# A change to a kernel

A Trainium2 kernel in raw Bass. Each change is traced through the code before it is run; then its result is given, and at the end why.

## The inputs

From the reference program:

~~~python
D_MODEL = 1024
BATCH = 1
SEQ = 256
DEPTH = 2
N_MEM = 256
EPS = 1e-6
MOBA_HEADS = 8
MOBA_HEAD_DIM = 64
MOBA_BLOCK = 256
MOBA_TOPK = 3
MOBA_Q_CHUNK = 64
A_WIDTH = MOBA_HEADS * MOBA_HEAD_DIM
POOL_WINDOWS = (2, 4, 8, 16)
POOL_GROUP = 128
POOL_WIDTH = POOL_GROUP * len(POOL_WINDOWS)
EV_IN = 3 * A_WIDTH + POOL_WIDTH
EV_MIX = A_WIDTH + POOL_WIDTH
SGU_GROUPS = 4
SGU_GROUP = 128
SGU_CHUNK = 128
SGU_WIDTH = SGU_GROUPS * SGU_GROUP
DN_HEADS = 4
DN_HEAD_DIM = 128
DN_WIDTH = DN_HEADS * DN_HEAD_DIM
DN_CONV = 4
DN_CHUNK = 64
OD_SPLITS = [2 * SGU_WIDTH, 2 * SGU_WIDTH + 3 * DN_WIDTH,
             2 * SGU_WIDTH + 4 * DN_WIDTH, 2 * SGU_WIDTH + 4 * DN_WIDTH + DN_HEADS]
OD_IN = 2 * SGU_WIDTH + 4 * DN_WIDTH + 2 * DN_HEADS
OD_MIX = SGU_WIDTH + DN_WIDTH
XATTN_HEADS = 4
XATTN_HEAD_DIM = D_MODEL // XATTN_HEADS
D_FF = 256 * ((8 * D_MODEL // 3 + 255) // 256)
FFN_CONV = 3
N_EVEN = (DEPTH + 1) // 2
N_ODD = DEPTH // 2
RET_HEADS = 4
RET_DK = 256
NSA_HD = 64
def setup_inputs(seed=0):
    out = dict(first_inputs(seed))
    for name, value in second_inputs(seed + 1).items():
        if name != "x":
            out[name + "_2"] = value
    return out
def setup_inputs(seed=0):
    import zlib
    import numpy as np
    out = dict(_drawn_inputs(seed))
    spreads = {}
    factors = {'mem_norm': 8.0,
     'norm_xattn': 8.0,
     'sgu_ln_g': 8.0,
     'sgu_ln_b': 8.0,
     'sgu_b': 6.03,
     'dn_norm_g': 6.533,
     'norm_mix_g_2': 5.153,
     'cmp_pos_k_2': 8.0,
     'cmp_pos_v_2': 8.0,
     'norm_ffn_g_2': 5.214,
     'norm_final_g_2': 5.466}
    for name, (base, spread) in spreads.items():
        noise = np.random.default_rng([zlib.crc32(name.encode()), seed]).standard_normal(out[name].shape)
        drawn = base * np.exp(spread * noise) if base else spread * noise
        out[name] = __import__('jax').numpy.asarray(drawn.astype(out[name].dtype))
    for name, factor in factors.items():
        out[name] = (out[name] * factor).astype(out[name].dtype)
    return out
~~~

## The kernel

This version passes the check below. Parts that the changes do not touch are left out, as marked.

~~~python
from contextlib import ExitStack
import math
import numpy as np
import concourse.bass as bass
from concourse import mybir
F32 = mybir.dt.float32
F32R = mybir.dt.float32r
ALU = mybir.AluOpType
ACT = mybir.ActivationFunctionType
AX = mybir.AxisListType
P = 128
SEQ = 256
TT = SEQ // P
D = 1024
KT = D // P
# ... lines 16 to 23 left out
D_FF = 2816
FF_UNITS = D_FF // 256
FF_TILES = D_FF // P
DOWN_UNITS = (FF_TILES + 3) // 4
RET_HEADS, RET_DV = 4, 512
NSA_HEADS, NSA_GROUPS, NSA_HD = 16, 2, 64
CMP_LEN, CMP_STRIDE = 32, 16
N_CMP = (SEQ - CMP_LEN) // CMP_STRIDE + 1
BUCKETS = 32
RING = 2
UNIT = 4096
PIECE = 512
PIECES = UNIT // PIECE
REGION = 23300
HIDDEN_AT = 8384
HELD = 4
# ... lines 40 to 44 left out
    at, table = 0, {}
# ... lines 46 to 49 left out
def constants():
# ... lines 51 to 79 left out
    bucket = np.where(dist < 0, BUCKETS, np.where(dist < 16, dist, np.minimum(large, BUCKETS - 1)))
# ... lines 81 to 84 left out
    same = (i[:, None] // DN_CHUNK) == (i[None, :] // DN_CHUNK)
# ... lines 86 to 97 left out
    at, table, parts = 0, {}, []
    for name, a in c.items():
        a = np.asarray(a, np.float32)
        table[name] = (at, a.shape[1])
        parts.append(a)
# ... lines 103 to 108 stand in the diff
class Banks:
    def __init__(self, full, empty):
# ... lines 111 to 113 left out
    def take(self, pe, key, b):
        n = self.used[b]
        assert key not in self.uses, key
# ... lines 117 to 133 left out
    def after(self, name, i=0):
        return self.sem, i * len(self.names) + self.names.index(name) + 1
def build(nc, I, consts, out):
    ctx = ExitStack()
    with ctx:
# ... lines 139 to 145 left out
        x_hi = sb("x_hi", [P, KT, SEQ], F32R)
        x_lo = sb("x_lo", [P, KT, SEQ], F32R)
        w_hi = sb("w_hi", [P, HELD, PIECE], F32R)
        w_lo = sb("w_lo", [P, HELD, PIECE], F32R)
        xs = sb("xs", [P, TT, D])
        E = sb("E", [P, 4, 512])
        PT = sb("PT", [P, 2, 512])
# ... lines 153 to 155 left out
        rel = sb("rel", [BUCKETS + 1, NSA_HEADS])
# ... lines 157 to 208 left out
        i_mem, _ = at(o - TT * D, TT, D)
        i_rows, o = at(a1, N_ROWS_PAD // P, P)
# ... lines 211 to 217 left out
        f_y = []
# ... lines 219 to 244 left out
        bias, o = at(0, NSA_HEADS, 384)
        c_decay, o = at(o, RET_HEADS, 384)
        c_cos, o = at(o, SEQ)
        c_sin, o = at(o, SEQ)
        c_cmp, o = at(o, TT, N_CMP)
# ... lines 250 to 286 left out
        onehot = [E[:, 0, :], E[:, 1, :]]
        gain_row = xnT[:, 0:4, :].rearrange("p a b -> p (a b)")
        bank = [ctx.enter_context(nc.psum_tensor(f"bank{b}", [P, 512], F32)) for b in range(8)]
# ... lines 290 to 293 left out
        w_hi_ready = sem("w_hi_ready")
        w_lo_ready = sem("w_lo_ready")
# ... lines 296 to 300 left out
        first_loads = sem("first_loads")
        x_loads = sem("x_loads")
        mem_loads = sem("mem_loads")
        const_loads = sem("const_loads")
        params_loaded = sem("params_loaded")
        bias_loads = sem("bias_loads")
        gain_loads = sem("gain_loads")
        table_saved = sem("table_saved")
        block2_loads = sem("block2_loads")
# ... lines 310 to 317 left out
        zero_ready = sem("zero_ready")
# ... lines 319 to 322 left out
        ff_conv = sem("ff_conv")
        ff_act = sem("ff_act")
# ... lines 325 to 359 left out
        for L in range(2):
# ... lines 361 to 463 left out
        def gains(key):
# ... lines 465 to 468 left out
            r0 = ROWS[name][0] + 8 * (L % 2)
            return lambda k: vecs[:, r0 + k:r0 + k + 1]
# ... lines 471 to 475 left out
        DV = Steps(dn_dve, ["conv0", "conv1", "conv2", "vn", "squares", "shifted", "g", "logs", "diag_a", "diag_b",
                            "shift_a", "shift_b", "A", "QK"] + [f"T{v}" for v in range(6)]
                   + [f"{s}{c}" for c in range(4) for s in ("vnew", "state")] + ["osq", "d_out"])
        DP = Steps(dn_pool, ["zero_xp", "zero_vn", "B0", "B1", "B2", "B3", "B4", "B5", "orstd"])
# ... lines 480 to 486 stand in the diff
                self.key, self.seq, self.at, self.kw = key, seq, ring_at, kw
        def causal_block1():
            out = []
            for a in range(A_HEADS):
                out.append(Head(("A", a), a, a, cross=False, n_exp=a,
                                q=lambda t, a=a: e_qT[:, a // 2, t * P:(t + 1) * P],
                                k=lambda n, a=a: e_kz[:, a, 0:n], bias=c_causal, gate=None,
# ... lines 494 to 503 left out
        def nsa_heads(i):
            out = []
            for a in range(NSA_HEADS):
                for b, (kk, vv) in enumerate(((n_ks, n_vs), (n_kw, n_vw))):
                    g, par, n = a // 8, a % 2, 2 * a + b
                    out.append(Head(("N", i, n), 16 + i * 32 + n, n, cross=False, n_exp=8 + i * 32 + n,
                                    q=lambda t, a=a: n_qT[:, a // 2, t * P:(t + 1) * P],
                                    k=lambda m, kk=kk, g=g, par=par: kk[:, 2 * g + par, 0:m],
                                    bias=bias[:, a, :], gate=lambda t, a=a, b=b: n_gate[:, t, 3 * a + 1 + b:3 * a + 2 + b],
# ... lines 513 to 520 left out
        def _(pe):
# ... lines 522 to 524 left out
            x_parts = (x_hi, x_lo)
# ... lines 526 to 529 left out
            def turn_h(key, n):
                for half_key in before_norm(key)[n] if key != "0m" else []:
                    B.wait_emptied(pe, half_key)
                for k in range(4 * n, 4 * n + 4):
                    b = 4 + k % 4
                    B.take(pe, (key, "hT", k), b)
                    for t in range(TT):
                        m = tr(bank[b][:, t * P:(t + 1) * P], h[:, t, k * P:(k + 1) * P], ident[:, :])
                    m.then_inc(full[b], 1)
            def spread_rstd(key):
                pe.wait_ge(rstd_ready, RMS.index(key) + 1)
                B.take(pe, (key, "R"), 7)
# ... lines 542 to 548 stand in the diff
                    b = b0 + c // 2
                    open_bank = c % 2 == 0 and kh == 0
                    if open_bank:
                        B.take(pe, (name, c // 2), b)
                    if open_bank and name in AFTER_NORM:
# ... lines 554 to 559 stand in the diff
                    for k in range(4):
                        if c == 0 and key:
                            x_ready(key, 4 * kh + k)
                        start = kh == 0 and k == 0 and name not in AFTER_NORM
                        stop = kh == 1 and k == 3 and (c % 2 == 1 or name not in AFTER_NORM)
                        m = mm(out_, view(w_hi)[:, k, :], x_hi[:, 4 * kh + k, :], start=start, stop=False)
                        if k == 0:
                            m.then_inc(piece_started, 1)
                        mm(out_, view(w_hi)[:, k, :], x_lo[:, 4 * kh + k, :], start=False, stop=False)
                        m = mm(out_, view(w_lo)[:, k, :], x_hi[:, 4 * kh + k, :], start=False, stop=stop)
                    if c % 2 and kh:
                        m.then_inc(full[b], 1)
            def split_token_major(name, x_hi, x_lo, key=None, second_half=None, after=None):
# ... lines 573 to 619 left out
            def channel_major(name, xT, tiles=4, width=512, finish=True, **kw):
                if name in SPLIT:
                    return split_channel_major(name, *xT, **kw)
                s, b0 = unit_at(name)
                w = ring[:, s, 0:KT * width].rearrange("p (k n) -> p k n", k=KT)
                for q in range(-(-tiles // 2)):
                    B.take(pe, (name, q), b0 + q)
                    for c in range(2 * q, min(2 * q + 2, tiles)):
                        for k in range(KT):
                            m = mm(bank[b0 + q][:, (c % 2) * SEQ:(c % 2 + 1) * SEQ], w[:, k, c * P:(c + 1) * P],
                                   xT[:, k, :], start=k == 0, stop=k == KT - 1)
                    m.then_inc(full[b0 + q], 1)
                if finish:
                    unit_done()
# ... lines 634 to 691 left out
            def values(hd):
# ... lines 693 to 713 left out
                mm(bank[7][:, c:c + SEQ], kw["v"](0), pt[:, 0:SEQ], start=first, stop=False)
                m = mm(bank[7][:, c + P:c + SEQ], kw["v"](1), pt[:, SEQ:384], start=False, stop=kw["last"])
# ... lines 716 to 721 stand in the diff
                tr(bank[r][:, 0:m], i_rows[0:m, r, :], ident[0:m, 0:m]).then_inc(full[r], 1)
            def cross(L):
                pe.wait_ge(mem_split, L + 1)
                channel_major(f"{L}xkv0", (mem_hi, mem_lo))
                turn_h(f"{L}x", 0)
                channel_major(f"{L}xkv1", (mem_hi, mem_lo))
                turn_h(f"{L}x", 1)
                for j in range(2, 4):
                    token_major(f"{L}xkv{j}", (mem_hi, mem_lo))
                spread_rstd(f"{L}x")
                channel_major(f"{L}xq0", x_parts, key=f"{L}x")
                channel_major(f"{L}xq1", x_parts)
# ... lines 734 to 741 left out
                key = f"{L}f"
                token_major(f"{L}xo0", x_parts)
# ... lines 744 to 751 stand in the diff
                    pe.wait_ge(ff_h, L * FF_UNITS + min(2 * (u + 1), FF_UNITS))
                def first_half():
                    if L < 3:
                        turn_h(f"{L + 1}m", 0)
# ... lines 756 to 763 stand in the diff
            channel_major("ek", x_parts)
            pe.wait_ge(zero_ready, 1)
            B.take(pe, "table", 4)
            mm(bank[4][0:NSA_HEADS, :], rel[:, :], onehot[1][0:BUCKETS + 1, :], start=True, stop=True).then_inc(full[4], 1)
            B.take(pe, "cmpbias", 5)
            for t in range(TT):
                for n in range(N_CMP):
                    x = 256 + t * P - (CMP_STRIDE * n + CMP_LEN - 1)
                    m = mm(bank[5][:, (t * N_CMP + n) * NSA_HEADS:(t * N_CMP + n + 1) * NSA_HEADS],
                           onehot[0][0:BUCKETS + 1, x:x + P], rel[:, :], start=True, stop=True)
            m.then_inc(full[5], 1)
            token_major("ev", x_parts)
            token_major("ep", x_parts)
# ... lines 777 to 787 left out
            for q in range(2):
                B.wait_emptied(pe, ("eq", q))
# ... lines 790 to 940 left out
            for i in range(2):
# ... lines 942 to 1055 left out
                for t in range(TT):
                    for q in range(2):
                        b = 4 + 2 * t + q
                        B.take(pe, ("mixT2", L, t, q), b)
                        for k in range(4):
                            m = tr(bank[b][:, k * P:(k + 1) * P], xs[:, t, (4 * q + k) * P:(4 * q + k + 1) * P], ident[:, :])
# ... lines 1062 to 1065 left out
                token_major(f"{L}out0", x_parts)
                token_major(f"{L}out1", x_parts, after=lambda: turn_h(ffn_key, 0))
                ffn(L, g_hi, g_lo)
        @block.sync
# ... lines 1070 to 1091 stand in the diff
                else:
                    sp.wait_ge(unit_read, whole_number[name] + 1)
            def load_constants():
                for dst, name in ((c_pool.rearrange("p a b c -> p (a b c)"), "pool"), (c_causal, "causal"), (c_cum, "cum"),
                                  (c_total, "total"), (c_chunk0, "chunk0"), (c_chunk1, "chunk1"), (c_ones, "ones"),
                                  (c_dmask, "dmask"), (c_dmask_t, "dmask_t"), (c_upper, "upper")):
                    c, w = CONST[name]
                    sp.dma_start(dst, consts[:, c:c + w]).then_inc(const_loads, 16)
                c = CONST["level0"][0]
                sp.dma_start(c_level.rearrange("p a b -> p (a b)"), consts[:, c:c + 6 * P]).then_inc(const_loads, 16)
                sp.dma_start(e_poolw, I["pool_w"][0].rearrange("g c d -> c g d")).then_inc(const_loads, 16)
                sp.dma_start(wba[:, :, :], I["od_w_in"][0][:, 3072:3080].rearrange("(k p) n -> p k n", p=P)).then_inc(const_loads, 16)
                sp.dma_start(dn_row[:, 0, :], I["dn_dt_bias"].broadcast_to([P, 4])).then_inc(const_loads, 16)
                sp.dma_start(dn_row[:, 1, :], I["dn_a_log"].broadcast_to([P, 4])).then_inc(const_loads, 16)
                sp.dma_start(dn_g[:, :], I["dn_norm_g"].broadcast_to([P, P])).then_inc(const_loads, 16)
# ... lines 1107 to 1112 stand in the diff
                for dst, src in halves:
                    sp.dma_start(dst(n % RING), src).then_inc(landed[n % RING], 16)
            for n in range(4):
                sp.wait_ge(h_done, n + 1)
                v = np.s_[n % TT * P:(n % TT + 1) * P, n // TT * 512:(n // TT + 1) * 512]
                sp.dma_start(out[0][v], h[:, n % TT, n // TT * 512:(n // TT + 1) * 512]).then_inc(stored, 16)
            sp.wait_ge(stored, 64)
        @block.gpsimd
        def _(pool):
            tt, ts = nc.gpsimd.tensor_tensor, nc.gpsimd.tensor_scalar
            nc.gpsimd.memset(half[:, :], -0.5)
# ... lines 1124 to 1129 stand in the diff
                    tt(rstd2[:, :], ms2[:, :], half[:, 0:2], ALU.pow).then_inc(rstd_ready, 1)
                elif key == "2m":
                    tt(rstd2[:, :], ms2[:, :], half[:, 0:2], ALU.pow)
                    pool.drain()
                    tt(rstd[:, :], rstd[:, :], rstd2[:, :], ALU.mult).then_inc(rstd_ready, 1)
                else:
                    tt(rstd[:, :], ms[:, :], half[:, 0:2], ALU.pow).then_inc(rstd_ready, 1)
            def remainders(*names, first=0, end=None):
                for name in names:
                    for p in range(first, end or pieces(name)):
# ... lines 1140 to 1153 stand in the diff
            remainders("0xkv3", "0xq0", "0xq1", "0xo0", "0xo1")
            def ffn(L):
                remainders(f"{L}up0")
                reciprocal_rms(f"{L}f")
                remainders(*[f"{L}up{j}" for j in range(1, FF_UNITS)], *[f"{L}down{j}" for j in range(DOWN_UNITS)])
            ffn(0)
            remainders("ozu")
            reciprocal_rms("1m")
            nc.gpsimd.memset(d_xp[:, :, 0:DN_CONV - 1], 0.0)
            nc.gpsimd.memset(d_state, 0.0).then_inc(*DP.mark("zero_xp"))
            remainders("ozv", "odq", "odk")
# ... lines 1165 to 1171 left out
            pool.wait_ge(*DV.after("A"))
# ... lines 1173 to 1186 left out
            for i in range(2):
# ... lines 1188 to 1198 left out
                for r in range(8):
                    following = (f"{L}gr1", f"{L}gr2", f"{L}gr3", f"{L}ma0")[r // 2]
# ... lines 1201 to 1223 left out
        def _(act):
            A = nc.scalar.activation
            def copy(o, i_, **kw):
                return A(o, i_, ACT.Copy, **kw)
            def round_weights(name, first=0, end=None):
                if name not in SPLIT:
                    return
                s = wait_landed(act, name)
                for p in range(first, end or pieces(name)):
                    if first_piece[name] or p >= HELD:
                        act.wait_ge(piece_started, first_piece[name] + (p - HELD + 2))
                    src, view = piece_of(name, s, p)
                    copy(view(w_hi), src).then_inc(w_hi_ready, 1)
# ... lines 1237 to 1242 left out
            def high_x(key, ks):
                z, g = NORMS.index(key), gains(key)
                for k in ks:
                    half_key, src = turned_bank(key, k)
                    B.wait_full(act, half_key)
                    copy(x_hi[:, k, :], src, scale=g(k)).then_inc(x_hi_ready, 1)
# ... lines 1249 to 1263 left out
            def exps(hd):
# ... lines 1265 to 1271 left out
                else:
                    B.wait_emptied(act, (hd.key, "S"))
                    A(E[:, r, 0:P], E[:, r, 0:P], ACT.Exp, bias=nmax[:, r, 0:1], scale=-1.0, accum_out=sums[:, r, 0:1])
                    A(E[:, r, P:384], E[:, r, P:384], ACT.Exp, bias=nmax[:, r, 1:2], scale=-1.0,
                      accum_out=sums[:, r, 1:2]).then_inc(exp_ready, 1)
            def probabilities(hd):
# ... lines 1278 to 1280 left out
                copy(PT[:, hd.at % 2, 0:n], bank[b][:, 0:n]).then_inc(empty[b], 1)
            def evacuate(key, dst, **kw):
                b = B.uses[key][0]
                B.wait_full(act, key)
                n = int(np.prod(dst.shape[1:]))
                src = bank[b][:, 0:n]
                if len(dst.shape) == 3:
# ... lines 1288 to 1293 stand in the diff
            round_weights("ek")
            round_weights("ev")
            B.wait_full(act, "table")
            copy(xs_table, bank[4][0:NSA_HEADS, 0:3 * P]).then_inc(empty[4], 1)
            B.wait_emptied(act, "table")
            act.dma_start(scratch.rearrange("q a x -> a q x"),
                          xs_table.unsqueeze(1).broadcast_to([NSA_HEADS, P, 3 * P])).then_inc(table_saved, 16)
# ... lines 1301 to 1307 stand in the diff
            def cross(L):
                round_weights(f"{L}xkv0")
# ... lines 1310 to 1322 left out
            def ffn_conv(L):
                first_unit(f"{L}up0", f"{L}f")
                r0 = ROWS["ffn_conv"][0] + L * 3 * 2 * FF_TILES + 2 * 2 * FF_TILES
                def last_tap(j, q):
                    n = L * FF_UNITS + j
                    key = (f"{L}up{j}", q)
                    b = B.uses[key][0]
                    act.wait_ge(ff_scaled, 2 * n + q + 1)
                    if q == 0 and n >= 2:
                        act.wait_ge(ff_h, n - 1)
                    for c in range(2):
# ... lines 1334 to 1363 stand in the diff
            act.dma_start(d_ws, I["sgu_w"][0].rearrange("g t s -> t g s")).then_inc(params_loaded, 16)
            act.dma_start(d_lng, I["sgu_ln_g"].broadcast_to([P, 512])).then_inc(params_loaded, 16)
            act.dma_start(d_lnb, I["sgu_ln_b"].broadcast_to([P, 512])).then_inc(params_loaded, 16)
            for n, dst, following in (("zu", d_zu, "ozv"), ("zv", d_zv, "odq")):
                round_weights(following)
                act.wait_ge(rstd_ready, RMS.index("1m") + 1)
                for t in range(TT):
                    evacuate((f"o{n}", "t", t), dst[:, t, :], func=ACT.Gelu_apprx_tanh, scale=rstd[:, t:t + 1])
            def silu(j):
                act.wait_ge(*DV.after(f"conv{j}"))
                v = d_cv[:, 4 * j:4 * j + 4, :]
                A(v, v, ACT.Silu).then_inc(*DA.mark(f"silu{j}"))
# ... lines 1376 to 1387 left out
            A(small[:, 1, :], small[:, 0, :], ACT.Abs).then_inc(*DA.mark("abs"))
# ... lines 1389 to 1392 left out
            A(small[:, 3, :], small[:, 2, :], ACT.Ln, bias=1.0).then_inc(*DA.mark("softplus"))
            B.wait_full(act, "gc")
            copy(small[:, 6:8, :].rearrange("p a b -> p (a b)"), bank[5][:, 0:16])
            A(small[:, 8:10, :].rearrange("p a b -> p (a b)"), bank[5][:, 16:32], ACT.Exp).then_inc(empty[5], 1)
# ... lines 1397 to 1428 left out
            for i in range(2):
# ... lines 1430 to 1471 left out
                for t in range(TT):
                    B.wait_full(act, (f"{L}kv_c", "t", t))
                    copy(n_vw[:, t, :, 64:P], bank[4 + t][:, 0:P].rearrange("p (a b) -> p a b", a=2), scale=rstd[:, t:t + 1])
                    A(n_gate[:, t, :], bank[4 + t][:, P:P + 48], ACT.Sigmoid, scale=rstd[:, t:t + 1]).then_inc(empty[4 + t], 1)
                round_weights(f"{L}qn0", 0, HELD - 1)
                act.wait_ge(*ND.after("x", i))
                for j in range(2):
                    B.wait_full(act, ("hid", L, j))
                    A(n_hid[j], bank[6][0:2 * N_CMP, 0:256], ACT.Gelu_apprx_tanh).then_inc(empty[6], 1)
# ... lines 1481 to 1512 left out
                for j in range(FF_UNITS):
                    if j + 1 < FF_UNITS:
                        round_weights(f"{L}up{j + 1}")
                    if j >= 2:
                        act.wait_ge(ff_h, L * FF_UNITS + j - 1)
                    act.wait_ge(ff_scaled, 2 * (L * FF_UNITS + j) + 1)
# ... lines 1519 to 1521 left out
            B.wait_full(act, (f"3up{FF_UNITS - 1}", 1))
            act.dma_start(gain_row, I["norm_final_g_2"].rearrange("(o n) -> o n", o=1).broadcast_to([P, D])).then_inc(gain_loads, 16)
        @block.vector
        def _(dve):
# ... lines 1526 to 1531 left out
            def mean_square(src, dst):
# ... lines 1533 to 1541 left out
                stt(dst, h_mv[:, :, 1], EPS, dst, ALU.add, ALU.add).then_inc(ms_ready, 1)
# ... lines 1543 to 1548 left out
            def low_x(key, ks):
                z, g = NORMS.index(key), gains(key)
                for k in ks:
                    half_key, src = turned_bank(key, k)
                    dve.wait_ge(x_hi_ready, KT * z + k + 1)
                    stt(x_lo[:, k, :], src, g(k), x_hi[:, k, :], ALU.mult, ALU.subtract).then_inc(empty[4 + k % 4], 1)
            def spread_rstd(key):
                B.wait_full(dve, (key, "R"))
                nc.vector.tensor_copy(R_b[:, :], bank[7][:, 0:SEQ]).then_inc(empty[7], 1)
                drain()
# ... lines 1559 to 1565 left out
            def whole_x():
                for q in range(4):
                    v = np.s_[:, 2 * q:2 * q + 2, :]
                    m = tt(xnT[v], x_hi[v], x_lo[v], ALU.add)
                m.then_inc(xn_ready, 1)
# ... lines 1571 to 1594 left out
            def finish():
# ... lines 1596 to 1603 left out
                dve.wait_ge(gain_loads, 32)
                for n in range(2):
                    for t in range(TT):
                        v = h[:, t, n * 512:(n + 1) * 512]
                        stt(v, v, rstd[:, t:t + 1], gain_row[:, n * 512:(n + 1) * 512], ALU.mult, ALU.mult).then_inc(h_done, 1)
# ... lines 1609 to 1625 left out
                    m = nc.vector.tensor_tensor_reduce(E[:, r, lo:hi], bank[b][:, lo:hi], kw["bias"][:, lo:hi], -1.0, 3e38,
                                                       ALU.add, ALU.min, nmax[:, r, t:t + 1])
# ... lines 1628 to 1644 left out
            def evacuate(key, dst):
# ... lines 1646 to 1650 left out
                nc.vector.tensor_copy(dst, src).then_inc(empty[b], 1)
            dve.wait_ge(first_loads, FIRST_LOADS * 16)
            def evacuate_scaled(key, dst, scale=1.0):
                b = B.uses[key][0]
                B.wait_full(dve, key)
                stt(dst, bank[b][:, :].rearrange("p (a b) -> p a b", a=2), scale, two(R_b[:, :]), ALU.mult, ALU.mult).then_inc(empty[b], 1)
# ... lines 1657 to 1662 left out
            dve.wait_ge(x_loads, 16)
            mean_square(h, ms[:, :])
            r0 = ROWS["final_norm"][0]
            r1 = ROWS["norm_mix_g_2"][0]
            tt(g_both[:, :], vecs[:, r0:r0 + KT], vecs[:, r1:r1 + KT], ALU.mult)
            dve.wait_ge(mem_loads, 16)
            mean_square(i_mem, ms2[:, :])
            dve.wait_ge(rstd_ready, RMS.index("mem") + 1)
            for t in range(TT):
                ts(xs[:, t, :], i_mem[:, t, :], rstd2[:, t:t + 1], None, ALU.mult).then_inc(xs_ready, 1)
# ... lines 1673 to 1675 left out
            r0 = ROWS["mem_norm"][0]
            for t in range(TT):
                for q in range(2):
                    B.wait_full(dve, ("mem", "xT", t, q))
                    b = 4 + 2 * t + q
                    tt(memT[:, 4 * q:4 * q + 4, t * P:(t + 1) * P], bank[b][:, :].rearrange("p (a b) -> p a b", a=4),
                       spread(vecs[:, r0 + 4 * q:r0 + 4 * q + 4], P), ALU.mult).then_inc(empty[b], 1)
# ... lines 1683 to 1708 left out
            for q in range(2):
                B.wait_full(dve, ("poolout", q))
                b = B.uses[("poolout", q)][0]
                r0 = ROWS["pool_scale"][0] + 2 * q
# ... lines 1713 to 1718 left out
                tt(x_lo[v], mixT[v], x_hi[v], ALU.subtract).then_inc(empty[b], 1)
# ... lines 1720 to 1732 left out
            def scale_bank(key):
                b = B.uses[key][0]
                B.wait_full(dve, key)
                v = bank[b][:, :].rearrange("p (a b) -> p a b", a=2)
                tt(v, v, two(R_b[:, :]), ALU.mult).then_inc(ff_scaled, 1)
# ... lines 1738 to 1742 left out
            def ffn_conv(L):
                norm(f"{L}f")
                spread_rstd(f"{L}f")
                r0 = ROWS["ffn_conv"][0] + L * 3 * 2 * FF_TILES
                def earlier_taps(j, q):
                    b, y = B.uses[(f"{L}up{j}", q)][0], f_y[j % 2]
                    dve.wait_ge(ff_in, 2 * (L * FF_UNITS + j) + q + 1)
                    for tap in (1, 0):
                        late = 2 - tap
                        if tap == 0:
                            drain()
                        for c in range(2):
                            row = r0 + tap * 2 * FF_TILES + q * FF_TILES + 2 * j + c
                            m = stt(y[:, 2 * q + c, late:], bank[b][:, c * SEQ:(c + 1) * SEQ - late], vecs[:, row:row + 1],
                                    y[:, 2 * q + c, late:], ALU.mult, ALU.add)
                    m.then_inc(empty[b], 1)
                    drain()
# ... lines 1760 to 1768 stand in the diff
                    split_hidden(product.rearrange("p (a b) -> p a b", a=2), f_hi, f_lo, j)
# ... lines 1770 to 1777 stand in the diff
            drain()
            for t in range(TT):
                m = nc.vector.bn_aggr(mv[:, t, :], stats[:, t, :])
            m.then_inc(*SG.mark("stats"))
            r0 = ROWS["dn_conv"][0]
# ... lines 1783 to 1801 left out
            tt(d_wsT, bank[5][:, :].rearrange("p (a b) -> p a b", a=4),
               c_upper.rearrange("p (o n) -> p o n", o=1).broadcast_to([P, 4, P]), ALU.mult).then_inc(empty[5], 1)
# ... lines 1804 to 1806 left out
            for v, op in ((d_lng, ALU.mult), (d_lnb, ALU.add)):
                drain()
                for t in range(TT):
# ... lines 1810 to 1815 stand in the diff
                for g in range(SGU_G):
                    m = stt(xs[:, t, g * P:(g + 1) * P], bank[6 + t][:, g * P:(g + 1) * P], vecs[:, b0 + g:b0 + g + 1],
# ... lines 1818 to 1822 left out
            row = lambda j: dn_row[:, j:j + 1, :].broadcast_to([P, 2, 4])
# ... lines 1824 to 1833 left out
            stt(pair(4), pair(4), -1.0, small[:, 19:20, 0:4].broadcast_to([P, 2, 4]), ALU.mult, ALU.mult).then_inc(*DV.mark("g"))
# ... lines 1835 to 1852 left out
            for dst, s, step in ((d_U, 12, "diag_a"), (d_T, 13, "diag_b")):
                tt(dst, eye, spread(S(s), P), ALU.mult).then_inc(*DV.mark(step))
            for dst, n, mask, op, step in ((d_A, "rowa", c_dmask, ALU.add, "shift_a"), (d_QK, "rowb", c_dmask_t, ALU.subtract, "shift_b")):
                for t in range(TT):
                    B.wait_full(dve, (n, t))
                    tt(dst[:, 4 * t:4 * t + 4, :], bank[6 + t][:, :].rearrange("p (a b) -> p a b", a=4),
                       mask.rearrange("p (o n) -> p o n", o=1).broadcast_to([P, 4, P]), op).then_inc(empty[6 + t], 1)
# ... lines 1860 to 1880 left out
            nc.vector.tensor_copy(small[:, 22, 0:1], small[:, 15, 0:1]).then_inc(*DV.mark("A"))
# ... lines 1882 to 1944 left out
            def leave_block1():
                dve.wait_ge(rstd_ready, RMS.index("leave") + 1)
                dve.wait_ge(gain_loads, 16)
                for t in range(TT):
                    for n in range(2):
                        v = h[:, t, n * 512:(n + 1) * 512]
                        stt(v, v, rstd[:, t:t + 1], gain_row[:, n * 512:(n + 1) * 512], ALU.mult, ALU.mult)
                drain()
                mean_square(h, ms2[:, :])
            for i in range(2):
                L = 2 + i
# ... lines 1956 to 1962 stand in the diff
                    tt(scaled[:, :], table, R_b[:, :], ALU.mult)
                drain()
                for r in range(8):
# ... lines 1966 to 1969 left out
                    for n, table in enumerate((R_cos, R_sin)):
                        dst = E[:, 2 * (r % 2) + n, :].rearrange("p (a b) -> p a b", a=2)
                        m = tt(dst, src, two(table[:, :]), ALU.mult)
                    m.then_inc(empty[b], 1)
                    drain()
                    dst = (r_qT if r < 4 else r_kT)[:, 2 * (r % 4):2 * (r % 4) + 2, :]
                    xc = E[:, 2 * (r % 2), :].rearrange("p (a b) -> p a b", a=2)
                    xsn = E[:, 2 * (r % 2) + 1, :].rearrange("p (a b) -> p a b", a=2)
# ... lines 1978 to 1983 stand in the diff
                def retention_low(a):
# ... lines 1985 to 1990 left out
                for a in range(RET_HEADS):
                    tiles = [(t, 2 * a + t, 6 + t, xs[:, t, (a % 2) * 512:(a % 2 + 1) * 512]) for t in range(TT)]
# ... lines 1993 to 2029 left out
                for j, n in enumerate(("cmp_pos_k_2", "cmp_pos_v_2")):
                    r0 = ROWS[n][0]
# ... lines 2032 to 2059 left out
                for t in range(TT):
                    tt(pc[:, t], pc[:, t], c_cmp[:, t:t + 1, :].broadcast_to([P, NSA_HEADS, N_CMP]), ALU.mult)
# ... lines 2062 to 2068 left out
                B.wait_emptied(dve, (f"{L}kv_c", "t", 1))
                tt(n_s[:, 0, :].rearrange("p (t a) -> p t a", t=2), n_s[:, 1, :].rearrange("p (t a) -> p t a", t=2),
# ... lines 2071 to 2077 stand in the diff
                        B.wait_emptied(dve, (f"{L}mb{n}", "t", t))
                        B.wait_full(dve, (f"{L}onsa{n}", "t", t))
                        b = B.uses[(f"{L}onsa{n}", "t", t)][0]
                        v = xs[:, t, n * 512:(n + 1) * 512]
                        tt(v, bank[b][:, :], v, ALU.mult).then_inc(empty[b], 1)
                drain()
                for t in range(TT):
                    tt(xs[:, t, :], xs[:, t, :], y_ret[:, t, :], ALU.add).then_inc(mix_ready, 1)
                evacuate_turned("mixT2", L, i=1 + i)
                norm(f"{L}f")
                spread_rstd(f"{L}f")
                for j in range(FF_UNITS):
                    for q in range(2):
                        scale_bank((f"{L}up{j}", q))
                    B.wait_emptied(dve, (f"{L}up{j}", 0))
# ... lines 2093 to 2104 left out
def vector_rows(a):
    n = 1
    for s in a.shape:
        n *= s
    names = " ".join(f"d{j}" for j in range(len(a.shape)))
    flat = a.rearrange(f"{names} -> ({names})") if len(a.shape) > 1 else a
    return flat.rearrange("(r c) -> r c", c=P)
# ... lines 2112 to 2116 left out
def kernel(**inputs):
# ... lines 2118 to 2126 left out
    consts = nc.dram_tensor("constants", CONST_DATA.shape, F32, kind="ExternalInput").ap()
# ... lines 2128 to 2131 left out
~~~

## The check

Each version is built for the chip and then run in the instruction-level simulator with its race detector on. The run must end, and the outputs must be finite and agree with the reference within bounds. A version can fail by a data race, a semaphore race, a deadlock, NaN or inf, wrong values, a read of memory that it has not written, or a refusal by the build. The simulator fills memory that was never written with NaN and refuses most reads of bytes that still belong to an earlier tile.

## Change 1, to the kernel above

~~~diff
--- before.py
+++ after.py
@@ -103,6 +103,7 @@
         at += a.shape[1]
     return table, np.ascontiguousarray(np.concatenate(parts, 1))
 FIRST_LOADS, CONST_LOADS, PARAMS = 20, 16, 3
+BIAS_LOADS = 12
 CONST, CONST_DATA = constants()
 ROWS, N_ROWS = rows_of_vectors()
 N_ROWS_PAD = -(-N_ROWS // P) * P
@@ -480,7 +481,7 @@
         SG = Steps(sgu_stats, ["stats"])
         ND = Steps(nsa_dve, ["x", "cz", "pc"])
         NA = Steps(nsa_act, ["exp"])
-        xs_table = PT[0:NSA_HEADS, 0, 0:3 * P]
+        xs_table = xs[0:NSA_HEADS, 0, 0:3 * P]
         scratch = nc.dram_tensor("distance_table", (P, NSA_HEADS, 3 * P), F32, kind="Internal").ap()
         class Head:
             def __init__(self, key, seq, ring_at, **kw):
@@ -542,7 +543,7 @@
                 for t in range(TT):
                     m = tr(bank[7][:, t * P:(t + 1) * P], rstd[:, t:t + 1].broadcast_to([P, P]), ident[:, :])
                 m.then_inc(full[7], 1)
-            def split_channel_major(name, x_hi, x_lo, key=None, second_half=None):
+            def split_channel_major(name, x_hi, x_lo, key=None, second_half=None, before_last=None):
                 b0 = 2 * (index[name] % 2)
                 for p in range(PIECES):
                     c, kh = channel_part(name, p)
@@ -554,6 +555,8 @@
                         mm(bank[b][:, :], nothing[:, 0:P], nothing[:, P:P + PIECE], start=True, stop=False)
                     if p == 2 and second_half:
                         second_half()
+                    if p == PIECES - 1 and before_last:
+                        before_last()
                     out_ = bank[b][:, (c % 2) * SEQ:(c % 2 + 1) * SEQ]
                     split_piece(name, p)
                     view = piece_of(name, 0, p)[1]
@@ -716,6 +719,8 @@
                 if kw["o_last"]:
                     m.then_inc(full[7], 1)
             pe.wait_ge(first_loads, FIRST_LOADS * 16)
+            pe.wait_ge(x_loads, 16)
+            turn_h("0m", 0)
             for r in range(N_ROWS_PAD // P):
                 B.take(pe, ("vec", r), r)
                 m = min(P, N_ROWS - r * P)
@@ -744,8 +749,8 @@
                 token_major(f"{L}xo1", x_parts, after=lambda: turn_h(key, 0))
             def ffn(L, h_hi, h_lo):
                 key = f"{L}f"
-                channel_major(f"{L}up0", x_parts, key=key, second_half=lambda: turn_h(key, 1))
-                spread_rstd(key)
+                channel_major(f"{L}up0", x_parts, key=key, second_half=lambda: turn_h(key, 1),
+                              before_last=lambda: spread_rstd(key))
                 for j in range(1, FF_UNITS):
                     channel_major(f"{L}up{j}", x_parts)
                 def ready(u):
@@ -756,8 +761,6 @@
                 rows_projection(f"{L}down", DOWN_UNITS, h_hi, h_lo, FF_TILES, ready, first_half)
             for r in range(4):
                 B.wait_emptied(pe, ("vec", r))
-            pe.wait_ge(x_loads, 16)
-            turn_h("0m", 0)
             channel_major("eq", x_parts, key="0m", second_half=lambda: turn_h("0m", 1))
             spread_rstd("0m")
             turn_memory()
@@ -1070,22 +1073,6 @@
         def _(sp):
             sp.dma_start(ident[:, :], consts[:, CONST["ident"][0]:CONST["ident"][0] + P]).then_inc(first_loads, 16)
             sp.dma_start(h[:, :, :], I["x"][0].rearrange("(t p) n -> p t n", p=P)).then_inc(x_loads, 16)
-            n = 1
-            for name, (r0, count) in ROWS.items():
-                src = vector_rows(I[name])
-                done = 0
-                while done < count:
-                    r = r0 + done
-                    k = min(count - done, P - r % P)
-                    sp.dma_start(i_rows[r % P:r % P + k, r // P, :], src[done:done + k, :]).then_inc(first_loads, 16)
-                    done += k
-                    n += 1
-            for j, name in enumerate(("bucket", "bucket_rev")):
-                c = CONST[name][0]
-                sp.dma_start(onehot[j][0:BUCKETS + 1, :], consts[0:BUCKETS + 1, c:c + 512]).then_inc(first_loads, 16)
-            sp.dma_start(rel[0:BUCKETS, :], I["rel_bias_2"]).then_inc(first_loads, 16)
-            assert n + 3 == FIRST_LOADS, n + 3
-            sp.dma_start(i_mem, I["mem"][0].rearrange("(t p) n -> p t n", p=P)).then_inc(mem_loads, 16)
             def slot_free(name):
                 if name in SPLIT:
                     sp.wait_ge(w_lo_ready, first_piece[name] + pieces(name))
@@ -1107,6 +1094,7 @@
                 assert CONST_LOADS == 16
             for n, (name, halves) in enumerate(units):
                 if n == RING:
+                    sp.dma_start(i_mem, I["mem"][0].rearrange("(t p) n -> p t n", p=P)).then_inc(mem_loads, 16)
                     load_constants()
                 if n >= RING:
                     slot_free(units[n - RING][0])
@@ -1124,6 +1112,7 @@
             nc.gpsimd.memset(small[:, :, :].rearrange("p a b -> p (a b)"), 0.0)
             pool.drain()
             nc.gpsimd.memset(rel[BUCKETS:BUCKETS + 1, :], -FAR).then_inc(zero_ready, 1)
+            pool.drain()
             def reciprocal_rms(key):
                 pool.wait_ge(ms_ready, RMS.index(key) + 1)
                 if key == "mem":
@@ -1140,14 +1129,14 @@
                         pool.wait_ge(w_hi_ready, first_piece[name] + (p + 1))
                         src, view = piece_of(name, index[name] % RING, p)
                         tt(view(w_lo), src, view(w_hi), ALU.subtract).then_inc(w_lo_ready, 1)
+            remainders("eq")
+            reciprocal_rms("0m")
             pool.drain()
             B.wait_full(pool, ("vec", 3))
             nc.gpsimd.memset(e_kz.rearrange("p a b -> p (a b)"), 0.0)
             nc.gpsimd.memset(e_vz.rearrange("p a b c -> p (a b c)"), 0.0)
             pool.drain()
             nc.gpsimd.memset(small[:, 23, :], 0.0).then_inc(zero_ready, 1)
-            remainders("eq")
-            reciprocal_rms("0m")
             reciprocal_rms("mem")
             remainders("ek", "ev", "ep", "0mix0", "0mix1", "0xkv0", "0xkv1", "0xkv2")
             reciprocal_rms("0x")
@@ -1288,6 +1277,21 @@
                     src = src.rearrange("p (a b) -> p a b", a=dst.shape[1])
                 f = kw.pop("func", ACT.Copy)
                 A(dst, src, f, **kw).then_inc(empty[b], 1)
+            n = 1
+            for name, (r0, count) in ROWS.items():
+                src = vector_rows(I[name])
+                done = 0
+                while done < count:
+                    r = r0 + done
+                    k = min(count - done, P - r % P)
+                    act.dma_start(i_rows[r % P:r % P + k, r // P, :], src[done:done + k, :]).then_inc(first_loads, 16)
+                    done += k
+                    n += 1
+            for j, name in enumerate(("bucket", "bucket_rev")):
+                c = CONST[name][0]
+                act.dma_start(onehot[j][0:BUCKETS + 1, :], consts[0:BUCKETS + 1, c:c + 512]).then_inc(first_loads, 16)
+            act.dma_start(rel[0:BUCKETS, :], I["rel_bias_2"]).then_inc(first_loads, 16)
+            assert n + 3 == FIRST_LOADS, n + 3
             for q in range(4):
                 B.wait_emptied(act, ("vec", q))
             first_unit("eq", "0m")
@@ -1301,7 +1305,6 @@
             B.wait_full(act, "cmpbias")
             copy(cmpbias[:, :, :, :].rearrange("p a b c -> p (a b c)"), bank[5][:, 0:TT * N_CMP * NSA_HEADS]).then_inc(empty[5], 1)
             round_weights("ep")
-            act.wait_ge(table_saved, 16)
             heads(causal_block1())
             for j in range(2):
                 round_weights(f"0mix{j}")
@@ -1334,30 +1337,42 @@
                         row = r0 + q * FF_TILES + 2 * j + c
                         m = copy(f_y[j % 2][:, 2 * q + c, :], bank[b][:, c * SEQ:(c + 1) * SEQ], scale=vecs[:, row:row + 1])
                     m.then_inc(ff_in, 1)
+                def silu(j):
+                    act.wait_ge(ff_conv, L * FF_UNITS + j + 1)
+                    A(bank[4 + j % 2][:, :], f_y[j % 2][:, 0:2, :].rearrange("p a b -> p (a b)"), ACT.Silu).then_inc(ff_act, 1)
                 for j in range(FF_UNITS):
                     following = f"{L}up{j + 1}" if j + 1 < FF_UNITS else f"{L}down0"
-                    round_weights(following, 0, HELD - 1)
-                    last_tap(j, 0)
-                    early = HELD if j + 1 < FF_UNITS else HELD - 1
-                    round_weights(following, HELD - 1, early)
-                    last_tap(j, 1)
-                    act.wait_ge(ff_conv, L * FF_UNITS + j + 1)
-                    A(bank[4 + j % 2][:, :], f_y[j % 2][:, 0:2, :].rearrange("p a b -> p (a b)"), ACT.Silu).then_inc(ff_act, 1)
-                    round_weights(following, early)
-                    if L == 1 and j == 0:
-                        load_block2()
+                    if j == 0:
+                        round_weights(following, 0, HELD)
+                        last_tap(j, 0)
+                        last_tap(j, 1)
+                        round_weights(following, HELD, HELD + 1)
+                        silu(j)
+                        round_weights(following, HELD + 1)
+                    else:
+                        last_tap(j, 0)
+                        round_weights(following, 0, 2)
+                        silu(j)
+                        round_weights(following, 2, HELD - 1 if j + 1 == FF_UNITS else HELD)
+                        last_tap(j, 1)
+                        round_weights(following, HELD - 1 if j + 1 == FF_UNITS else HELD)
+                    if L == 1:
+                        for part in ((0,), (), (1, 2), (3, 4), (5, 6), (7, 8), (9, 10), (11, 12))[j] if j < 8 else ():
+                            load_block2(part)
                 for j in range(1, DOWN_UNITS):
                     round_weights(f"{L}down{j}")
-            def load_block2():
-                act.dma_start(gain_row, I["final_norm"].rearrange("(o n) -> o n", o=1).broadcast_to([P, D])).then_inc(gain_loads, 16)
-                for dst, name in ((c_cos, "cos"), (c_sin, "sin"), (c_decay.rearrange("p a b -> p (a b)"), "decay"),
-                                  (c_cmp.rearrange("p a b -> p (a b)"), "cmpmask")):
-                    c, w = CONST[name]
-                    act.dma_start(dst, consts[:, c:c + w]).then_inc(block2_loads, 16)
-                act.wait_ge(table_saved, 16)
-                for n, x in enumerate((255, 127, 255)):
-                    src = bass.AP(scratch.tensor, x, [[NSA_HEADS * 3 * P - 1, P], [3 * P, NSA_HEADS], [1, P]])
-                    act.dma_start(bias[:, :, n * P:(n + 1) * P], src).then_inc(bias_loads, 16)
+            def load_block2(part):
+                if part == 0:
+                    act.dma_start(gain_row, I["final_norm"].rearrange("(o n) -> o n", o=1).broadcast_to([P, D])).then_inc(gain_loads, 16)
+                    for dst, name in ((c_cos, "cos"), (c_sin, "sin"), (c_decay.rearrange("p a b -> p (a b)"), "decay"),
+                                      (c_cmp.rearrange("p a b -> p (a b)"), "cmpmask")):
+                        c, w = CONST[name]
+                        act.dma_start(dst, consts[:, c:c + w]).then_inc(block2_loads, 16)
+                    act.wait_ge(table_saved, 16)
+                elif part <= BIAS_LOADS:
+                    n, a = (part - 1) // 4, (part - 1) % 4 * 4
+                    src = bass.AP(scratch.tensor, (255, 127, 255)[n] + a * 3 * P, [[NSA_HEADS * 3 * P - 1, P], [3 * P, 4], [1, P]])
+                    act.dma_start(bias[:, a:a + 4, n * P:(n + 1) * P], src).then_inc(bias_loads, 16)
             cross(0)
             ffn_conv(0)
             first_unit("ozu", "1m")
@@ -1760,9 +1775,13 @@
                     if q == 0:
                         nc.vector.tensor_copy(small[:, 22, 0:1], small[:, 15, 0:1]).then_inc(ff_conv, 1)
                 for j in range(FF_UNITS):
-                    for q in range(2):
-                        scale_bank((f"{L}up{j}", q))
-                        earlier_taps(j, q)
+                    scale_bank((f"{L}up{j}", 0))
+                    if j == 0:
+                        scale_bank((f"{L}up{j}", 1))
+                    earlier_taps(j, 0)
+                    if j:
+                        scale_bank((f"{L}up{j}", 1))
+                    earlier_taps(j, 1)
                     dve.wait_ge(ff_act, L * FF_UNITS + j + 1)
                     product = bank[6 + j % 2][:, :]
                     tt(product, bank[4 + j % 2][:, :], f_y[j % 2][:, 2:4, :].rearrange("p a b -> p (a b)"), ALU.mult)
@@ -1770,8 +1789,8 @@
             cross(0)
             ffn_conv(0)
             norm("1m")
+            spread_rstd("1m")
             whole_x()
-            spread_rstd("1m")
             for t in range(TT):
                 B.wait_emptied(dve, ("ozv", "t", t))
                 nc.vector.bn_stats(stats[:, t, :], d_zv[:, t, :])
@@ -1810,6 +1829,7 @@
                     m = tt(d_zv[:, t, :], d_zv[:, t, :], v, op)
             m.then_inc(*DV.mark("vn"))
             B.wait_emptied(dve, ("ozu", "t", 1))
+            dve.wait_ge(table_saved, 16)
             b0 = ROWS["sgu_b"][0]
             for t in range(TT):
                 B.wait_full(dve, ("sgu", t))
@@ -1956,7 +1976,6 @@
                 norm(f"{L}m")
                 if i == 0:
                     leave_block1()
-                whole_x()
                 spread_rstd(f"{L}m")
                 dve.wait_ge(block2_loads, 64)
                 for table, scaled in ((c_cos, R_cos), (c_sin, R_sin)):
@@ -1978,6 +1997,7 @@
                     tt(dst[:, 0, :], xc[:, 0, :], xsn[:, 1, :], ALU.subtract)
                     tt(dst[:, 1, :], xc[:, 1, :], xsn[:, 0, :], ALU.add).then_inc(rotated, 1)
                 drain()
+                whole_x()
                 for a in range(RET_HEADS):
                     B.wait_full(dve, ("rs", L, a))
                     tt(E[:, a, 0:384], bank[4 + a % 2][:, 0:384], c_decay[:, a, :], ALU.mult).then_inc(empty[4 + a % 2], 1)
@@ -2071,7 +2091,7 @@
                    n_gate.rearrange("p t (a g) -> p t a g", g=3)[:, :, :, 0], ALU.mult)
                 drain()
                 tt(flat, flat, spread(n_s[:, 0, :], N_CMP), ALU.mult).then_inc(*ND.mark("pc"))
-                dve.wait_ge(bias_loads, 48)
+                dve.wait_ge(bias_loads, BIAS_LOADS * 16)
                 heads(nsa_heads(i), store_mixed)
                 for n in range(2):
                     for t in range(TT):
~~~

### Trace

1. The hunks, in order.
- `BIAS_LOADS = 12`: a new constant.
- `xs_table` moves from `PT` to `xs[0:16, 0, 0:384]`.
- `split_channel_major` gains `before_last`, called at p = 7.
- PE start: the `x_loads` wait and `turn_h("0m", 0)` move ahead of the `vec` transposes (banks 4-7 and 0-3).
- PE `ffn`: `spread_rstd` (bank 7) now runs inside up0, before its last piece.
- SP: the row, bucket and rel loads go to ACT (`first_loads`). `i_mem` is loaded at n == RING.
- Pool: one drain is added, and `remainders("eq")` and `reciprocal_rms("0m")` now precede the `e_kz`/`e_vz` memsets.
- ACT: the `table_saved` wait before the heads is removed. `ffn_conv` is reordered, and `load_block2` is cut into parts.
- DVE: `scale_bank` is reordered, two `whole_x` calls come later, a `table_saved` wait is added before the SGU result, and the bias wait becomes 192.

2. Start of PE. `turn_h("0m", 0)` reads `h` and `ident`. `x_loads >= 16` and `first_loads >= 320` stand before it. It takes banks 4-7 once each, then `vec` takes 0-3. Could the transposes wait for a bank that needs `vecs`? These are the first uses of banks 4-7, so nothing must be emptied. ACT's `high_x`, which uses the gains, starts after `B.wait_emptied(act, ("vec", q))`, so its gains exist. No cycle.

3. `first_loads`: SP gives one increment of 16 (`ident`), and ACT gives the rest. The loop starts at `n = 1` and the assert still checks 20 in total. Waits are for the full 320, so no partial value from two queues is read as completion. ACT may issue HWDGE copies. `rel[0:32]` and the Pool memset of `rel[32:33]` are disjoint partitions. Closed.

4. `i_mem`. Its DMA is issued after units 0 and 1, with no wait between, so SP cannot block before it. Might a buffer sharing its bytes now be written before the load? The region layout is left out. Previously the load had no ordering against any other writer except through `mem_loads` and DVE's read. Any writer safe then had to come after that read, and the read still follows `dve.wait_ge(mem_loads, 16)`. The DMA lies before the read, so this closes.

5. Pool. `remainders("eq")` needs ACT's rounded pieces. Piece 7 needs `piece_started` at first + 5, hence PE in eq. Does eq on PE need the memsets? PE's printed `zero_ready` wait is for 1, after `ek`, and that increment comes before the moved calls. `half` is drained before `pow` reads it. The `e_kz` memset still waits for `("vec", 3)` full. The `ek` evacuation's wait for 2 is left out; eq does not depend on it in the printed lines.

6. `xs_table`. DVE writes `xs` from `i_mem`, PE transposes it in `turn_memory()`, and only later fills the `table` bank. ACT's copy waits for that bank, so the earlier `xs` reads are complete. The copy is drained by `B.wait_emptied(act, "table")` before the DMA. Who overwrites `xs` while the DMA reads it? The next printed writer is DVE's SGU `stt(xs[:, t, ...])`, and `dve.wait_ge(table_saved, 16)` now precedes it. Block 1 heads put values channel-major in bank 7 (`bank[7][:, c:c + SEQ]`), with no `xs` in the printed lines. Some DVE lines between are left out. `PT` no longer holds the table, so removing ACT's wait is consistent.

7. `spread_rstd` inside up0. PE stops before piece 7 until `rstd_ready` for `f`. Pool runs all of `remainders(up0)` first. Can these finish without piece 7? `round_weights` at p = 7 waits for `first_piece + 7 - 4 + 2 = first + 5`, that is pieces 0-4 started, and PE has started 0-6. Pool then does the reciprocal. DVE's mean square depends on `h`. Bank 7 was last taken by hT 7, emptied by `low_x`, which needs `turn_h(key, 1)` at p = 2, already issued. No cycle for L = 0, 1. For L = 2, 3 Pool's lines are left out; the `ffn` helper has the right order.

8. ACT in `ffn_conv`, j = 0. Rounding up1 p = 3 needs first(up1) + 1, which is piece 0 of up1 started, before ACT touches up0's banks. Can PE start up1 then? up0 uses banks b0, b0+1 and up1 the other pair, already emptied after the projection before the norm. p = 4 comes after both taps and needs piece 1 started. Closed.

9. j = 1: `last_tap(1,0)` waits for `ff_scaled` 3, which DVE gives first. DVE's `earlier_taps(1,0)` waits for `ff_in` 3, then raises `ff_conv` to 2. `silu(1)` takes it and writes bank 5. DVE then scales q = 1 (`ff_scaled` 4). ACT meanwhile rounds up2 p = 2, 3. p = 3 needs up2 piece 0, hence up0 q0's bank, emptied at j = 0. `last_tap(1,1)` raises `ff_in` to 4. Then p = 7 needs up2 piece 4, hence up0 q1's bank, also emptied. The middle trip j = 5 is the same with the parity of the banks.

10. Last trip j = 10: down0 p = 0, 1, then silu, then p = 2 only, which needs up10 piece 7 started. p = 3 needs down0 started and stays after `last_tap(10,1)`, later than or equal to the old order. `silu(j)` overwrites bank 4 + j % 2 read by DVE for j-2; `act.wait_ge(ff_h, n - 1)` in `last_tap(j,0)` closes that. Products are in banks 6 and 7, so no bank is shared. At j = 0 DVE scales bank b0+1 while ACT reads b0, different banks.

11. `load_block2`. The tuple gives 0 at j = 0, nothing at 1, then 1-12 in pairs at j = 2..7. Each ordinal covers n = (part-1)//4 and four heads, so 3 x 4 = 12 loads, 192 increments, matching the wait. The largest address is 255 + 4608 + 127 x 6143 + 1152 + 127 = 786303, below 786432. The writes into `bias` are later than before, ending before block 2's read. `gain_row` is loaded at the same place.

12. `whole_x`. In block 2 it follows the rotation. It reads `x_hi`, `x_lo` and writes `xnT`; `leave_block1` has read `gain_row` before on the same queue, with a drain between. Is `xn_ready` now too late? If PE waited for it before `spread_rstd` or before the qr and kr units, DVE and PE would deadlock. PE's wait is in lines left out. Rotation inputs are the qr and kr units, which Pool splits, so they use `x_hi`/`x_lo` and not `xnT`. For "1m" the ozu/ozv/odq units are split as well. The printed lines show no cycle. `whole_x` still precedes DVE's wait for `rs`.

13. Weighing. No printed line gives a fault. The riskiest access is the table in `xs`, closed by the new `table_saved` wait on DVE. The remaining uncertainty is the unseen place of PE's `xn_ready` wait. The forecast is that the version passes.

Verdict before the run: it passes the check (chance of passing: 79 in 100).

### Result

The version passed the check. It also gave the right result on a Trainium2 chip.

## Why change 1 passed

A near version failed with a data race:

~~~text
RaceCondition: Serialization hazard (Pool instruction with Q7 core 0 writing SBUF partitions 32-47 then Pool instruction with Q7 core 2 writing SBUF partitions 32-47): the earlier instruction is Pool instruction #7 and engine Pool is only synchronized with Pool instructions through #6 when the current instruction issues; two Q7 cores both reading, or both writing, the same 16 SBUF partitions at the same time can corrupt data and hang the Pool engine (seen on trn2 hardware). Make the Pool engine wait for the earlier instruction's completion before it issues the current one.
Earlier instruction:
[cut]
~~~

From that version to this one:

~~~diff
--- before.py
+++ after.py
@@ -1113,4 +1113,5 @@
             pool.drain()
             nc.gpsimd.memset(rel[BUCKETS:BUCKETS + 1, :], -FAR).then_inc(zero_ready, 1)
+            pool.drain()
             def reciprocal_rms(key):
                 pool.wait_ge(ms_ready, RMS.index(key) + 1)
~~~

The easiest place to break was the start of the Pool queue. `nc.gpsimd.memset(rel[BUCKETS:BUCKETS + 1, :], -FAR)` starts at partition 32, and Pool cores are counted from an operand's start, so core 0 writes there. In an instruction starting at partition 0, core 2 writes partitions 32-47.

Before the change, the next Pool compute instruction was the `e_kz` memset, and the `pool.drain()` above `B.wait_full(pool, ("vec", 3))` separated the two. The change puts `remainders("eq")` ahead of that drain. Its first `tt(view(w_lo), src, view(w_hi), ALU.subtract)` would follow the memset with only waits on other engines' semaphores between. The added `pool.drain()` after the `rel` memset closes this.

The near version lacks exactly that line. Its message names core 0, then core 2, both writing partitions 32-47, with Pool synchronized only through #6 and #7 outstanding. #7 is likely the `rel` memset, and the later instruction likely the first `eq` subtraction; the message as shown, cut after "Earlier instruction:", prints neither.

The deciding rule, that two cores must not both write the same 16 partitions at once, comes from the message. The Trainium skill's GPSIMD engine reference adds that completion of one Pool instruction does not hold back the next.

The trace in hindsight. The forecast was right, but no step decided the real risk. Step 1 lists "one drain is added", and step 5 checks the moved calls for cycles, for `half` and for `("vec", 3)`, without asking what the new drain separates: core 0 and core 2 on partitions 32-47. The recount agrees: 20 first loads, 12 bias loads giving 192, largest address 786303 below 786432, and `piece_started` at first + 5 for piece 7. Steps 4, 5, 6, 7 and 12 leaned on left-out lines: the region layout, the `ek` evacuation, DVE lines around `xs`, Pool's lines for L = 2 and 3, and PE's `xn_ready` wait. The pass settles those for the simulator, and the correct chip run shows no harm there.

To carry over. When Pool work is moved ahead of a `pool.drain()`, check the Pool instruction now directly before it: if their start partitions differ, count the cores from each start and look for a drain or completion wait wherever two cores meet on the same 16 partitions.
